# A change to a kernel

A Trainium2 kernel in Tile. Each change is traced through the code before it is run; then its result is given, and at the end why.

## The inputs

From the reference program:

~~~python
D_MODEL = 1024
BATCH = 1
SEQ = 1024
DEPTH = 1
EPS = 1e-6
POOL_WINDOWS = (2, 4, 8, 16)
N_POOL_GROUPS = len(POOL_WINDOWS)
POOL_WIDTH = D_MODEL // 2
POOL_GC = POOL_WIDTH // N_POOL_GROUPS
HEAD_DIM = 64
N_Q_HEADS = (D_MODEL // 2) // HEAD_DIM
N_KV_HEADS = 2
GROUP = N_Q_HEADS // N_KV_HEADS
ATTN_WIDTH = N_Q_HEADS * HEAD_DIM
KV_WIDTH = N_KV_HEADS * HEAD_DIM
WINDOW = 128
BLOCK = 128
NEG_INF = -1e30
ROPE_THETA = 500000.0
ROT_DIM = HEAD_DIM // 4
N_BRANCHES = 2
GATE_WIDTH = N_BRANCHES * D_MODEL
IN_SPLITS = (POOL_WIDTH, POOL_WIDTH + ATTN_WIDTH, POOL_WIDTH + ATTN_WIDTH + KV_WIDTH,
             POOL_WIDTH + ATTN_WIDTH + 2 * KV_WIDTH)
IN_WIDTH = POOL_WIDTH + ATTN_WIDTH + 2 * KV_WIDTH + GATE_WIDTH
D_FF = 4 * D_MODEL
kernel_name = "hybrid_pool_swa_sink_gated_block"
_drawn_inputs = setup_inputs
def setup_inputs(seed: int = 0) -> dict:
    key = jax.random.key(seed)
    ks = jax.random.split(key, 16)
    nrm = jax.random.normal
    f32 = jnp.float32
    def gain(k):
        return 1.0 + 0.1 * nrm(k, (DEPTH, D_MODEL), f32)
    return {
        "x": nrm(ks[0], (BATCH, SEQ, D_MODEL), f32),
        "g_mix_pre": gain(ks[1]),
        "w_in": nrm(ks[2], (DEPTH, D_MODEL, IN_WIDTH), f32) * D_MODEL ** -0.5,
        "b_in": 0.02 * nrm(ks[3], (DEPTH, IN_WIDTH), f32),
        "w_pool": nrm(ks[4], (DEPTH, N_POOL_GROUPS, POOL_GC, POOL_GC), f32) * POOL_GC ** -0.5,
        "pool_scale": 1.0 + 0.1 * nrm(ks[5], (DEPTH, POOL_WIDTH), f32),
        "attn_sinks": 0.5 * nrm(ks[6], (DEPTH, N_Q_HEADS), f32),
        "w_branch_pool": nrm(ks[7], (DEPTH, POOL_WIDTH, D_MODEL), f32) * POOL_WIDTH ** -0.5,
        "w_branch_attn": nrm(ks[8], (DEPTH, ATTN_WIDTH, D_MODEL), f32) * ATTN_WIDTH ** -0.5,
        "w_out": nrm(ks[9], (DEPTH, D_MODEL, D_MODEL), f32) * D_MODEL ** -0.5,
        "g_mix_post": gain(ks[10]),
        "g_mlp_pre": gain(ks[11]),
        "w_up": nrm(ks[12], (DEPTH, D_MODEL, D_FF), f32) * D_MODEL ** -0.5,
        "w_down": nrm(ks[13], (DEPTH, D_FF, D_MODEL), f32) * D_FF ** -0.5,
        "g_mlp_post": gain(ks[14]),
    }
def setup_inputs(seed=0):
    import zlib
    import numpy as np
    out = dict(_drawn_inputs(seed))
    spreads = {}
    factors = {'b_in': 3.3, 'attn_sinks': 8.0}
    for name, (base, spread) in spreads.items():
        noise = np.random.default_rng([zlib.crc32(name.encode()), seed]).standard_normal(out[name].shape)
        drawn = base * np.exp(spread * noise) if base else spread * noise
        out[name] = __import__('jax').numpy.asarray(drawn.astype(out[name].dtype))
    for name, factor in factors.items():
        out[name] = (out[name] * factor).astype(out[name].dtype)
    return out
~~~

## The kernel

This version passes the check below. Parts that the changes do not touch are left out, as marked.

~~~python
import numpy as np
from contextlib import ExitStack, nullcontext
import concourse.bass as bass
import concourse.tile as tile
from concourse import mybir
from concourse._compat import with_exitstack
F32 = mybir.dt.float32
F32R = mybir.dt.float32r
AF = mybir.ActivationFunctionType
ALU = mybir.AluOpType
AX = mybir.AxisListType
P = 128
S = 1024
# ... lines 14 to 24 left out
NF = F // P
# ... lines 26 to 40 left out
def block_kernel(ctx: ExitStack, tc, xt, x, consts, vecs, sinks, b_qkv, g_post, g_mlp, g_mlp_post,
# ... lines 42 to 53 left out
    def nm(s):
        cnt[0] += 1
        return f"{s}_{cnt[0]}"
    def stage(shape):
        return st.tile([P] + shape, F32, tag="st", name=nm("st"))
# ... lines 59 to 62 left out
    ga_ = ctx.enter_context(tc.tile_pool(name="ga", bufs=6))
    ap_pool = tc.tile_pool(name="ap", bufs=1)
    ap_ = ap_pool.__enter__()
    def at(tag, bufs, shape, dt=F32):
        return ap_.tile([P] + shape, dt, tag=tag, name=nm(tag), bufs=bufs)
    def bank(tag, shape=None):
        return psum["pool"].tile([P] + (shape or [512]), F32, tag=tag, name=nm(tag), bufs=psum["bufs"][tag])
    def small(n=8, tag="sm"):
        return sp.tile([P, n], F32, tag=tag, name=nm(tag))
    def flat(t):
        return t.rearrange("p a b -> p (a b)")
    def f32(ap):
        return ap.bitcast(F32)
    def split(hi, lo, src, eng=dve, first=None):
        if first is None:
            act.copy(hi, src)
        else:
            first.tensor_copy(hi, src)
        return eng.tensor_tensor(lo, src, f32(hi), ALU.subtract)
# ... lines 82 to 138 left out
    xpool = tc.tile_pool(name="xp", bufs=16, side="right", reuse_waits="tile")
# ... lines 140 to 169 left out
    for k in range(NK):
# ... lines 171 to 190 left out
        q = wslot([2, 512]) if k < 6 else ga_.tile([P, 2, 512], F32R, tag="ga", name=nm("wq"))
        if k % 2 == 0:
            wkv.append(ga_.tile([P, 2, 2, 256], F32R, tag="ga", name=nm("wkv")))
# ... lines 194 to 303 left out
    def score(n, g):
# ... lines 305 to 309 left out
        s4 = scores[n][:, :, 2 * g:2 * g + 2, :]
# ... lines 311 to 321 left out
    def score_prev(n, g):
        s4, other = prev.pop((n, g))
# ... lines 324 to 343 left out
    def attend_t(n):
        s8 = scores.pop(n)
        pt = [at("s4", 4, [NH, P], F32R) for _ in range(2)]
        bs = bank("sc", [2, 4, P])
# ... lines 348 to 403 left out
    class Pairs:
# ... lines 405 to 415 left out
        def operand(self, p, i):
            r0, r1_ = self.raw[2 * p], self.raw.get(2 * p + 1)
            if i in (5, 6, 3):
                if p not in self.sums:
                    self.sums[p] = ga_.tile([P, 2, 4, P], F32, tag="ga", name=nm("ws"))
                    dve.tensor_tensor(self.sums[p][:, 0], r1_[:, :4], r1_[:, 4:], ALU.add)
                src, s2 = self.sums[p][:, 0], self.sums[p][:, 1]
# ... lines 423 to 442 left out
            t = self.sums[p] = ga_.tile([P, 2, 4, P], F32, tag="ga", name=nm("ws"))
# ... lines 444 to 457 left out
        def mm(self, b, p, i, kts=range(4), after=False):
# ... lines 459 to 502 left out
        def rest(self, p, f1, b6, b7, b5, done=(), then=None, b4=None):
# ... lines 504 to 535 left out
        return ga_.tile([P] + shape, F32R, tag="ga", name=nm("ar"))
    def half(p, i):
        if i == 1:
            gt.f0[p] = ga_.tile([P, S], F32, tag="ga", name=nm("f0"))
# ... lines 540 to 562 left out
    def wb_mm(gi):
        whi, wlo = wb[gi]
        t = ga_.tile([P, D], F32, tag="ga", name=nm("wt"))
        bs = [bank("mm") for _ in range(2)]
# ... lines 567 to 579 left out
    def others():
# ... lines 581 to 601 left out
        steps = [(p, i) for p in spilled + (6, 7) for i in (1, 2)]
        for j, (p, i) in enumerate(steps[:16]):
# ... lines 604 to 607 left out
            if i == 1:
                gt.load(2 * steps[j + 4][0])
# ... lines 610 to 631 left out
    def chain_steps(gis):
        for gi in gis:
            f, step = chains[gi]
            w = WINDOWS[gi]
            if gi % 2 == 0:
                t = g32([S])
            elif 2 * step < w:
                t = ga_.tile([P, S], F32, tag="ga", name=nm("t"))
            elif gi == 1:
# ... lines 641 to 643 left out
            dve.tensor_tensor(t[:, step:], f[:, step:], f[:, :S - step], ALU.add)
            dve.tensor_copy(t[:, :step], f[:, :step])
            if step == 1:
                chain_u.append((gi, f))
            chains[gi] = t, 2 * step
# ... lines 649 to 655 left out
    def pool_diff(gi):
        w, (t, step) = WINDOWS[gi], chains.pop(gi)
        dve.scalar_tensor_tensor(t[:, :w - 1], t[:, :w - 1], 1.0 * w, cst[:, C_CNT:C_CNT + w - 1], ALU.mult, ALU.mult)
        nc.gpsimd.dma_start(t, u_dram[gi], accum_op=ALU.add)
        pool_raw[gi] = t
    def pool_split(gi, tile_):
        hi, lo = ysp[gi] = [flat(tile_([2, 512])) for _ in range(2)]
# ... lines 663 to 665 left out
    def gate_first(f, b):
        act.copy(f, b)
# ... lines 668 to 679 left out
    def gate_close_third(m, f, b):
        act.copy(f[:, :512], b)
        gate_close(m, f)
    def gate_result():
        return flat(yy.tile([P, 2, 512], F32, tag="y", name=nm("z")))
# ... lines 685 to 687 left out
    def load_x(kt, place):
        for k in (kt, 4 + kt):
            t = place()
            nc.sync.dma_start(t, xt[k])
            raw_x.setdefault(kt, []).append(t)
# ... lines 693 to 702 left out
    def split_gate(kt, place):
        for names, src in zip((("T1", "T3"), ("T4", "T2")), raw_x.pop(kt)):
            hi, lo = place(), place()
            split(flat(hi), flat(lo), src)
            for i, n in enumerate(names):
                gt.X[n][kt] = hi[:, i, :], lo[:, i, :]
    for kt in range(4):
        for n, (k, th) in (("B11", (kt, 0)), ("B21", (4 + kt, 0)), ("B22", (4 + kt, 1))):
            gt.X[n][kt] = xs_[k][th]
    LOW, HIGH = range(4), range(4, 8)
    with tc.manual_schedule(engines={mybir.EngineType.PE, mybir.EngineType.DVE, mybir.EngineType.Activation}):
# ... lines 714 to 737 left out
        wps = stage([4, P])
# ... lines 739 to 752 left out
        split(wpt[:, 0], wpt[:, 1], wps)
        wpts.append(wpt)
        fill(3.7)
        for n in range(NT):
# ... lines 757 to 796 left out
            fill({5: 2.0, 6: 2.6, 7: 0.0}.get(n, 0.6))
            if n + 3 < NT:
                post_qkv(n + 3)
            if n == 4:
                load_x(0, lambda: at("qkv", 3, [S]))
                gt.load(16, at("qkv", 3, [NK, P]))
# ... lines 803 to 819 left out
    psum["pool"] = ctx.enter_context(tc.tile_pool(name="ps", bufs=4, space=bass.MemoryType.PSUM,
                                                reuse_waits="tile"))
    psum["bufs"] = {"at": 4, "mm": 4}
    gp_pool = tc.tile_pool(name="gp", bufs=17, reuse_waits="tile")
    gp = gp_pool.__enter__()
    def g32(shape):
        return gp.tile([P] + shape, F32, tag="g", name=nm("g"))
    def gr(shape):
        return gp.tile([P] + shape, F32R, tag="g", name=nm("gr"))
    def g_place():
        return g32([S])
    def load_f0(p):
        f = gt.f0[p] = ga_.tile([P, S], F32, tag="ga", name=nm("f0")) if 1 <= p <= 7 else g32([S])
        nc.sync.dma_start(f, f_spill(p))
        if p not in (6, 7):
            nc.gpsimd.dma_start(f[:, :512], f_spill(p)[:, 512:], accum_op=ALU.add)
    def xp_tile(shape):
        return xp.tile([P] + shape, F32R, tag="x", name=nm("wx"))
    def load_pair_of(p):
        gt.load(2 * p)
        gt.load(2 * p + 1, xp.tile([P, NK, P], F32, tag="x", name=nm("r1")) if p < 6 and p % 2 == 0 else g32([NK, P]))
    with tc.manual_schedule(engines={mybir.EngineType.PE, mybir.EngineType.DVE, mybir.EngineType.Activation,
                                     mybir.EngineType.SP}):
        load_x(1, g_place)
        load_x(2, g_place)
        gt.m1(6, bank("mm"), ga_.tile([P, S], F32, tag="ga", name=nm("f0")))
        gt.split37(8, wslot)
        gt.split56(8, wslot)
        gt.m1(7, bank("mm"), ga_.tile([P, S], F32, tag="ga", name=nm("f0")))
# ... lines 849 to 859 left out
        held = g32([2, 512])
        b3 = {p: bank("at") for p in (8, 9)}
        gt.mm(b3[8], 8, 3)
        act.copy(held[:, 0, :], b3[8])
        gt.operand(9, 4)
        gt.mm(b3[9], 9, 3)
        act.copy(held[:, 1, :], b3[9])
        split_gate(1, lambda: gr([2, 512]))
        load_x(3, lambda: flat(yy.tile([P, 2, 512], F32, tag="y", name=nm("xr"))))
        scale_gate(2)
        act.activation(warm, r1[:, :1], AF.Sigmoid)
        late_banks = {(p, i): bank(t) for p, i, t in ((8, 6, "mm"), (8, 7, "mm"), (8, 5, "at"), (8, 4, "at"),
                                                      (9, 6, "mm"), (9, 7, "mm"), (9, 5, "at"), (9, 4, "at"))}
# ... lines 873 to 890 left out
    def early_sums(p):
        f1 = f1s[p] = gate_result()
        u2, v7 = gt.f0[p][:, 512:], f1[:, :512]
# ... lines 894 to 898 left out
        dve.tensor_tensor(f1[:, 512:], v7, b5, ALU.add)
# ... lines 900 to 909 left out
    def attn_hi(name, o, tile_):
        attn[name] = hi, _ = tile_([2, 512]), tile_([2, 512])
        act.copy(flat(hi), flat(attn_raw[o]))
    def attn_lo(name, o):
        hi, lo = attn[name]
        dve.tensor_tensor(flat(lo), flat(attn_raw[o]), flat(f32(hi)), ALU.subtract)
# ... lines 916 to 920 left out
    def attn_diff(o, other):
        t = attn_raw[o]
        act.activation(flat(t), flat(t), AF.Identity, scale=-1.0)
        nc.gpsimd.dma_start(t, attn_src(*other), accum_op=ALU.add)
    def attn_sum(dst, a, b):
        d, a, b = (flat(attn_raw[o]) for o in (dst, a, b))
# ... lines 927 to 933 left out
    MANUAL = {mybir.EngineType.PE, mybir.EngineType.DVE, mybir.EngineType.Activation,
              mybir.EngineType.Pool}
    V, U = slice(512, 1024), slice(0, 512)
    with tc.manual_schedule(engines=MANUAL):
# ... lines 938 to 942 left out
        gt.mm(gt.chain[0], 0, 6, after=True)
        act.copy(gt.f0[0][:, V], gt.chain[0])
        gt.split56(1, xp_tile)
        gt.m5(0, bank("at"))
# ... lines 947 to 949 left out
        gt.mm(gt.chain[0], 0, 7, after=True)
        gt.split37(1, wslot)
        for p in range(1, 7):
# ... lines 953 to 957 left out
            chain_steps(STEPS.get(p, ()))
# ... lines 959 to 961 left out
            f0, f1 = gt.f0.pop(p - 1), gate_result()
            act.copy(f1[:, V], b)
            dve.tensor_tensor(f1[:, V], f1[:, V], e, ALU.add)
# ... lines 965 to 969 left out
            act.copy(gt.f0[p][:, V], c)
# ... lines 971 to 976 left out
            act.copy(f1[:, U], b)
            dve.tensor_tensor(f1, f1, rb, ALU.mult)
# ... lines 979 to 984 left out
            gate_sigmoid(2 * p - 1, f1)
            dve.tensor_tensor(f0, f0, rb, ALU.mult)
            if p == 6:
                attn_hi("B11", (0, 0), yp_tile)
            gt.split37(p + 1, wslot)
            gate_sigmoid(2 * p - 2, f0)
            gt.m5(p, bank("at"))
# ... lines 992 to 996 left out
            if p == 6:
                attn_lo("B11", (0, 0))
                attn_diff((0, 0), (1, 0))
    def gate_load(m):
        t = g32([S])
# ... lines 1002 to 1005 left out
    def ba_load(p):
        t = ba_raw[p] = stage([NK, P])
        nc.sync.dma_start(t[:, :4], w_ba[2 * p])
        nc.sync.dma_start(t[:, 4:6], w_ba[2 * p + 1][:, 2:])
    def ba_sum(p):
        q = ba_sums[p] = stage([NK, P])
        nc.sync.dma_start(flat(q), s_dram[p])
# ... lines 1013 to 1015 left out
    def ba_put(p, items, hi, lo):
        for j, i in enumerate(items):
            ba_w[p, i] = tuple(t[:, 2 * j:2 * j + 2] for t in (hi, lo))
    def ba_split(p):
        for a, b, items in ((0, 4, (1, 2)), (4, 6, (4,))):
            t = wslot([2, b - a, P])
            split(flat(t[:, 0]), flat(t[:, 1]), flat(ba_raw[p][:, a:b]))
            ba_put(p, items, t[:, 0], t[:, 1])
    def ba_sums_hi(p):
        hi = wslot([NK, P])
        act.copy(flat(hi), flat(ba_sums[p]))
        ba_sums[p] = ba_sums[p], hi
    def ba_sums_lo(p):
        q, hi = ba_sums.pop(p)
        lo = wslot([NK, P])
        dve.tensor_tensor(flat(lo), flat(q), flat(f32(hi)), ALU.subtract)
        ba_put(p, (5, 6, 3, 7), hi, lo)
    def ba_mm(b, p, i, after=False):
        w, xo = ba_w.pop((p, i)), attn[OPERAND[i]]
        for kt in range(2):
            for j, (wh, xh) in enumerate(PASSES):
                pe.matmul(b, w[wh][:, kt, :], xo[xh][:, kt, :], start=not after and kt == 0 and j == 0,
                          stop=kt == 1 and j == 2, skip_group_check=after)
    def ba_m1(p):
        ba_first[p], ba_chain[p] = bank("at"), bank("mm")
        ba_mm(ba_first[p], p, 1)
        act.copy(ba_chain[p], ba_first[p])
    def ba_m2(p):
        b, z = ba_first.pop(p), ba_z[p][0]
        ba_mm(b, p, 2, after=True)
        dve.tensor_tensor(z[:, U], z[:, U], b, ALU.mult)
    def ba_m6(p):
        ba_f[p] = ga_.tile([P, S], F32, tag="ga", name=nm("fv"))
        ba_mm(ba_chain[p], p, 6, after=True)
        act.copy(ba_f[p][:, U], ba_chain[p])
    def ba_m5(p):
        ba_fifth[p] = bank("at")
        ba_mm(ba_fifth[p], p, 5)
    def ba_m7(p):
        f, z = ba_f[p][:, V], ba_z[p][1]
        ba_mm(ba_chain[p], p, 7, after=True)
        act.copy(f, ba_chain[p])
# ... lines 1058 to 1061 left out
        ba_mm(b, p, 4, after=True)
# ... lines 1063 to 1065 left out
        ba_mm(b, p, 3, after=True)
        dve.tensor_tensor(f, f, b, ALU.add)
        dve.tensor_tensor(z[:, V], z[:, V], f, ALU.mult)
    with tc.manual_schedule(engines=MANUAL):
        c, e, f0 = gt.chain.pop(6), gt.fifth.pop(6), gt.f0.pop(6)
        f1, g0, g1 = gate_result(), gt.f0.pop(7), g32([S])
        u2, b6 = g0[:, V], bank("at")
# ... lines 1073 to 1077 left out
        act.copy(f1[:, V], c)
        dve.tensor_tensor(f1[:, V], f1[:, V], e, ALU.add)
        gt.operand(7, 4)
        gt.mm(c, 6, 4, after=True)
        dve.tensor_tensor(u2, u2, b6, ALU.add)
        attn_block("B21", (0, 1), yp_tile)
        act.copy(f1[:, U], c)
        gt.mm(e, 6, 3, after=True)
        dve.tensor_tensor(f1, f1, rb, ALU.mult)
        ba_split(0)
        gate_sigmoid(13, f1)
        b7, b5 = bank("mm"), bank("at")
# ... lines 1090 to 1100 left out
        gt.mm(b7, 7, 4, after=True)
# ... lines 1102 to 1108 left out
        gt.mm(b5, 7, 3, after=True)
# ... lines 1110 to 1116 left out
        for p in range(4):
# ... lines 1118 to 1138 left out
            if p == 0:
                attn_block("T4", (0, 1), yp_tile)
                attn_block("B22", (1, 1), ar)
# ... lines 1142 to 1162 left out
    def split_half(tile_, src):
        t = tile_([2, 512])
        split(t[:, 0, :], t[:, 1, :], src)
        return t[:, 0, :], t[:, 1, :]
    def merged(m):
        zp = zm[m]
        first, second = zp[:, :512], zp[:, 512:]
        if m < 4:
            if m % 2 == 0:
                s3raw.append(ga_.tile([P, 2, 512], F32, tag="ga", name=nm("s3")))
            Am["A11"][m] = split_half(gr, first)
            dve.tensor_tensor(s3raw[m // 2][:, m % 2, :], first, second, ALU.subtract)
        else:
            k = m - 4
            s2, s1 = zm[k][:, :512], zm[k][:, 512:]
            Am["A12"][k] = split_half(ar, first)
            dve.tensor_tensor(s1, second, s1, ALU.subtract)
            dve.tensor_tensor(s2, s2, s1, ALU.add)
# ... lines 1181 to 1185 left out
    def wo_split(name, c, src, tile_):
        hi, lo = tile_(name + "h"), tile_(name + "l")
        split(hi, lo, flat(src))
# ... lines 1189 to 1191 left out
    def wo_raw(name, c, tile_):
        h, j = {"B11": (0, 0), "B12": (0, 1), "B21": (1, 0), "B22": (1, 1)}[name]
# ... lines 1194 to 1196 left out
    def wo_add(t, name, c):
        h, j = {"B11": (0, 0), "B12": (0, 1), "B21": (1, 0), "B22": (1, 1)}[name]
        nc.gpsimd.dma_start(t, wo_rows(c, h, j), accum_op=ALU.add)
# ... lines 1200 to 1205 left out
    def bp_load(m):
        wraw_of[m] = stage([4, P])
        nc.sync.dma_start(wraw_of[m], wbp_dram[m])
    def bp_split(m):
        t = wslot([2, 4, P])
        w_of[m] = t[:, 0], t[:, 1]
        split(*w_of[m], wraw_of.pop(m))
    def bp_mul(m):
# ... lines 1214 to 1218 left out
        zm.append(zp)
    b11 = {}
    with tc.manual_schedule(engines=MANUAL):
# ... lines 1222 to 1225 left out
        for m in range(8):
# ... lines 1227 to 1242 left out
            if m == 1:
                q1 = [wo_raw("B11", c, wraw) for c in range(2)]
                for c in range(2):
                    wo_add(q1[c], "B12", c)
            if m in (4, 5):
                b11[m - 4] = wo_raw("B11", m - 4, stage)
            if m in (5, 6):
                wo_split("B11", m - 5, b11[m - 5], wo_early)
    xpool.__exit__(None, None, None)
    xqpool = tc.tile_pool(name="xq", bufs=4, side="right", reuse_waits="tile")
    xq = xqpool.__enter__()
    opool = tc.tile_pool(name="wo", bufs=12, side="right", reuse_waits="tile")
# ... lines 1255 to 1259 left out
    b21 = [wo_raw("B21", c, stage) for c in range(2)]
# ... lines 1261 to 1273 left out
    def wo_mm(bs, a, w, after=False):
        for t in range(4):
            for k in range(4):
                for j, (ah, wh) in enumerate(PASSES):
                    pe.matmul(bs[t], Am[a][k][ah][:, t * P:(t + 1) * P], Wm[w][k][wh],
                              start=not after and k == 0 and j == 0, stop=k == 3 and j == 2, skip_group_check=after)
            yield t
    osq = sp.tile([P, 2, NT], F32, tag="osq", name="osq", bufs=1)
    nsq = sp.tile([P, NT], F32, tag="nsq", name="nsq", bufs=1)
    orr = sp.tile([P, NT], F32, tag="orr", name="orr", bufs=1)
    ort = sp.tile([P, 7, NT], F32, tag="ort", name="ort", bufs=1)
# ... lines 1285 to 1300 left out
    def load_res(n):
        xres[n] = g32([D])
# ... lines 1303 to 1309 left out
    raw = [None] * 4
    def tr_block(th, k):
        b = bank("at", [4, P])
        for i in range(4):
            pe.transpose(b[:, i, :], hs[4 * th + i][:, k * P:(k + 1) * P], ident)
        return flat(b)
    def build_first(kt, h):
        if h == 0:
            raw[kt] = g32([2, 512])
# ... lines 1319 to 1324 left out
        X["B21" if h else "B11"][kt] = t
    def tr_second(kt):
        return tr_block(1, kt), tr_block(1, 4 + kt)
    def build_second(kt, b12, b22):
        tmp = ga_.tile([P, 2, 512], F32, tag="ga", name=nm("tt"))
# ... lines 1330 to 1332 left out
        act.activation(t3, b12, AF.Identity, scale=g1)
        dve.scalar_tensor_tensor(r11, b12, g1, r11, ALU.mult, ALU.subtract)
        dve.scalar_tensor_tensor(t2, b22, g2, r11, ALU.mult, ALU.subtract)
        dve.scalar_tensor_tensor(t3, b22, g2, t3, ALU.mult, ALU.subtract)
        t = ar([2, 512])
        act.activation(t[:, 0, :], b22, AF.Identity, scale=g2)
        dve.scalar_tensor_tensor(t[:, 1, :], b22, g2, f32(t[:, 0, :]), ALU.mult, ALU.subtract)
        X["B22"][kt] = t
        both_splits("T3", "T2", kt, tmp)
        dve.tensor_tensor(r21, r21, t2, ALU.subtract)
    def both_splits(n1, n2, kt, src):
        hi, lo = (yy.tile([P, 2, 512], F32R, tag="y", name=nm(n1)) if kt == 0 else
                  fp.tile([P, 2, 512], F32R, tag="T", name=nm(n1)) for _ in range(2))
        split(flat(hi), flat(lo), flat(src))
        for i, n in enumerate((n1, n2)):
# ... lines 1348 to 1350 left out
    def up_close_first(f, b):
        act.activation(f, b, AF.Relu)
    f_odd = {}
    def up_close0(m, f):
        act.activation(f[:, 512:], f[:, 512:], AF.Relu)
        act.activation(f, f, AF.Square)
        def store():
            g = f_odd.pop(m + 1)
# ... lines 1359 to 1387 stand in the diff
    def up_close1(m, f):
        act.activation(f, f, AF.Relu)
        up_square(m, f)
    def up_square(m, f):
        act.activation(f, f, AF.Square)
        f_odd[m] = f
        nc.scalar.dma_start(f_dram[m // 2][:, 2:4, :], f.rearrange("p (a b) -> p a b", b=512))
    def up_close_third(m, f, b):
# ... lines 1396 to 1400 left out
    up = Pairs(w_up, up_big, lambda: g32([S]), up_close_first, up_close0, up_close1, up_close_third)
    X = up.X
    with tc.manual_schedule(engines=MANUAL):
        bp_mul(7)
        bm = [bank("mm") for _ in range(4)]
        merged(7)
        q3 = [wo_raw("B12", c, wraw) for c in range(2)]
        for c in range(2):
            wo_add(q3[c], "B22", c)
        for t in wo_mm(bm, "A11", "B11"):
            if t == 0:
                wo_split("B21", 0, b21[0], wo_tile)
            elif t == 1:
                wo_split("B21", 1, b21[1], wo_tile)
            else:
                wo_split("Q1", t - 2, q1[t - 2], wo_tile)
                wo_add(q1[t - 2], "B22", t - 2)
            ct[4 + t] = xq.tile([P, D], F32, tag="x1", name=nm("c2"))
            act.copy(ct[4 + t][:, :512], bm[t])
        flip(gpost_b[:, 512:], gpost_b[:, 512:])
        def s12(k):
            hi, lo = gr([D]), gr([D])
            split(hi, lo, zm[k])
            Am["S2"][k] = hi[:, :512], lo[:, :512]
            Am["S1"][k] = hi[:, 512:], lo[:, 512:]
        b22 = [wo_raw("B22", c, stage) for c in range(2)]
# ... lines 1427 to 1429 left out
        for t in wo_mm(bm, "A12", "B21", True):
            ct[t] = yy.tile([P, D], F32, tag="y", name=nm("c1"))
            act.copy(ct[t][:, :512], bm[t])
            sum4(t)
        for c in range(2):
            wo_split("B22", c, b22[c], wo_tile)
        ba = [bank("at") for _ in range(4)]
        for t in wo_mm(ba, "S1", "Q1"):
            act.copy(ct[4 + t][:, 512:], ba[t])
            Am["A22"][t] = split_half(ar, zm[4 + t][:, 512:])
            if t < 2:
                wo_split("Q2", t, q1[t], wo_tile)
                wo_add(q1[t], "B21", t)
# ... lines 1443 to 1448 left out
        bm = [bank("mm") for _ in range(4)]
        for t in wo_mm(bm, "S2", "Q2"):
            u = ct[4 + t]
            dve.tensor_tensor(u[:, :512], u[:, :512], bm[t], ALU.subtract)
            nc.gpsimd.dma_start(u[:, 512:], u[:, :512], accum_op=ALU.add)
# ... lines 1454 to 1458 left out
    CORE = {mybir.EngineType.PE, mybir.EngineType.DVE, mybir.EngineType.Activation}
    with tc.manual_schedule(engines={mybir.EngineType.PE}):
        for n in range(4):
            load_res(n)
        for t in wo_mm(ba, "S4", "B22", True):
# ... lines 1464 to 1479 left out
        bm = [bank("mm") for _ in range(4)]
# ... lines 1481 to 1511 left out
    fpool = tc.tile_pool(name="fp", bufs=12, side="right", reuse_waits="tile")
    fp = fpool.__enter__()
    NP = NF // 2
    NF0 = 7
    A_OF = {1: 0, 7: 1, 2: 2, 4: 3, 5: 4, 6: 5, 3: 6}
    B_OF = {"B11": (0, 0), "B12": (0, 1), "B21": (1, 0), "B22": (1, 1)}
    NS = NF // 4
    w_rows = w_dn.rearrange("(s k h) p n -> s h p k n", k=2, h=2)
    f_rows = f_dram.rearrange("(s k) p c n -> s c p k n", k=2)
    early_raw, opers = {}, {}
    def f_block(c, s_):
        return f_rows[s_, c]
    def w_block(name, s_):
        h, dj = B_OF[name]
        return w_rows[s_, h][:, :, dj * 512:(dj + 1) * 512]
    def m1_late(p):
        up.m1(p, bank("mm"), bcp.tile([P, S], F32, tag="bc", name=nm("f0")) if p < 6 else None)
# ... lines 1529 to 1531 left out
    with tc.manual_schedule(engines={mybir.EngineType.PE}):
# ... lines 1533 to 1583 left out
    def load_pair(p):
        up.load(2 * p)
        up.load(2 * p + 1, g32([NK, P]))
    load_pair(1)
    up.rest(0, ga_.tile([P, S], F32, tag="ga", name="f1_first"), b6, b7, bank("at"), done=(6, 7),
            b4=bank("mm"))
    for p in range(1, NP):
        first = p < NF0
        last = p == NP - 1
        for i in (6, 5, 7, 4, 3) if first else (1, 6, 2, 7, 5, 4, 3) if last else (1, 6, 2, 5, 7, 4, 3):
            up.operand(p, i)
        if p == NP - 1:
            for s_, (ft, wt) in ((0, (stage([2, 512]), stage([2, 512]))), (1, (stage([2, 512]), g32([2, 512]))),
                                 (2, (g32([2, 512]), g32([2, 512])))):
                nc.sync.dma_start(ft, f_block(A_OF[1], s_))
                nc.sync.dma_start(wt, w_block("B11", s_))
                early_raw[s_] = ft, wt
            fo = wslot([2, 512]), wslot([2, 512])
            split(*fo, early_raw[0][0])
            wo_ = gr([2, 512]), gr([2, 512])
            split(*wo_, early_raw[0][1])
            opers[1, 0] = fo, wo_
        if p < NP - 1:
            load_pair(p + 1)
        if last:
            up.m1(p, bank("at"))
        elif first:
            up.start(p, bank("mm"))
            up.m6(p)
        else:
            up.m1(p, bank("at"), chain=bank("mm"))
        if p > 1:
            up.m4(p - 1)
        if last:
            b6 = bank("at")
            up.mm(b6, p, 6)
        elif not first:
# ... lines 1621 to 1623 left out
        stores.pop(0)()
        if last:
            up.rest(p, g32([S]), b6, bank("mm"), bank("at"), done=(6,))
            stores.pop(0)()
            continue
        if not first:
            up.m2(p)
        up.m5(p, bank("at"))
        up.m7(p, g32([S]))
    flush()
    gfin_b = bcast(g_mlp_post, D)
    fpool.__exit__(None, None, None)
    gp_pool.__exit__(None, None, None)
    xqpool.__exit__(None, None, None)
    yp_pool.__exit__(None, None, None)
    rpool = tc.tile_pool(name="rp", bufs=24, side="right", reuse_waits="tile")
# ... lines 1640 to 1646 stand in the diff
        return raw_tile_of([2, 512])
    sq = sp.tile([P, 2, NT], F32, tag="fsq", name="fsq", bufs=1)
    rr = sp.tile([P, NT], F32, tag="frr", name="frr", bufs=1)
    junk = dl.tile([P, 512], F32, tag="junk", name="junk", bufs=1)
    res, xf = {}, {}
    def resident(name, s_):
        t = rp.tile([P, 2, 512], F32, tag="w", name=nm(name))
        nc.sync.dma_start(t, w_block(name, s_))
        res[name, s_] = t
    def streamed(name, s_):
# ... lines 1657 to 1663 stand in the diff
        else:
            ft = stage([2, 512]) if (i, s_) == (1, 3) else raw_tile()
            nc.sync.dma_start(ft, f_block(A_OF[i], s_))
            if i == 1:
# ... lines 1668 to 1691 stand in the diff
        else:
# ... lines 1693 to 1718 stand in the diff
        split(*w2, tt)
        w1, f1 = [ar([4, 256]) for _ in range(2)], [wslot([4, 256]) for _ in range(2)]
# ... lines 1721 to 1759 stand in the diff
            for j, (fh, wh) in enumerate(PASSES):
                pe.matmul(bs[t], fo[fh][:, k2, t * P:(t + 1) * P], wo_[wh][:, k2, :],
                          start=not after and s2 == 0 and k2 == 0 and j == 0,
                          stop=(s2, k2) == last[:2] and j == 2, skip_group_check=after)
    def fin_sq(n, dj, v):
        squared.append(act.activation(junk, v, AF.Square, scale=ROOT_D, accum_out=sq[:, dj, n:n + 1]))
    def fin_gain(dj, o, v):
        dve.tensor_tensor(o, v, gfin_b[:, dj * 512:(dj + 1) * 512], ALU.mult)
    def fin_half(n, dj, v):
        fin_sq(n, dj, v)
        fin_gain(dj, v, v)
    squared = []
    def read_x1(n, t):
        nc.sync.dma_start(flat(t), x1_dram[n])
        with tc.issue_after(squared[-1].ins):
            act.activation(flat(t), flat(t), AF.Identity, scale=ort[:, 4, n:n + 1])
        xf[n] = t
# ... lines 1777 to 1783 stand in the diff
        q = ort[:, 5, :]
        dve.reciprocal(ort[:, 4, :], r1)
        dve.tensor_tensor(q, r1, r1, ALU.mult)
        dve.scalar_tensor_tensor(q, q, EPS, nsq, ALU.mult, ALU.add)
        dve.scalar_tensor_tensor(ort[:, 6, :], q, EPS, q, ALU.mult, ALU.mult)
    def add_eps(ns, dj):
        dve.tensor_tensor(sq[:, dj, ns], sq[:, dj, ns], ort[:, 6, ns], ALU.add)
    def fin_out(n, hv):
        if n not in xf:
            read_x1(n, stage([2, 512]))
        for dj in (1, 0):
            o = xf[n][:, dj, :]
            dve.scalar_tensor_tensor(o, hv[dj][n % 4], rr[:, n:n + 1], o, ALU.mult, ALU.add)
            (nc.scalar if dj and n == NT - 1 else nc.sync).dma_start(out[n][:, dj * 512:(dj + 1) * 512], o)
    def last_tile(i, n, b, order):
        t = n - 4
        sums = small(2, "sq")
        b2 = bank("at", [256])
        for h, o in ((0, b[:, :256]), (1, b2)):
            c = slice(h * 256, (h + 1) * 256)
            for s2, k2, _ in order:
                fo, wo_ = opers[i, s2]
                for j, (fh, wh) in enumerate(PASSES):
                    pe.matmul(o, fo[fh][:, k2, t * P:(t + 1) * P], wo_[wh][:, k2, c],
                              start=h == 1 and k2 == 0 and j == 0, stop=k2 == 1 and j == 2, skip_group_check=h == 0)
# ... lines 1809 to 1815 left out
        s, ms, r, t2 = (small()[:, :1] for _ in range(4))
        act.activation(s, sums[:, 1:2], AF.Sqrt, bias=e)
        dve.scalar_tensor_tensor(c11[t], u[t], -0.5, gfin_b[:, :512], ALU.mult, ALU.mult)
        dve.tensor_tensor(ms, sums[:, 1:2], e, ALU.add)
        dve.reciprocal(r, s)
        dve.scalar_tensor_tensor(t2, r, r, ms, ALU.mult, ALU.mult)
        dve.scalar_tensor_tensor(t2, t2, 3.0, r, ALU.subtract, ALU.mult)
        xo = flat(xf[n])
        for q, a, b_, h in ((nc.scalar, 512, 1024, v[t]), (nc.sync, 0, 256, c11[t][:, :256]),
# ... lines 1825 to 1856 stand in the diff
            dve.scalar_tensor_tensor(v[t], v[t], -0.5, gfin_b[:, 512:], ALU.mult, ALU.mult)
            add_eps(slice(4, NT), 1)
            for n in range(4, NT):
# ... lines 1860 to 1924 stand in the diff
                dve.tensor_tensor(u[t], u[t], bs[t], ALU.add)
                fin_sq(n, 0, u[t])
                fin_gain(0, c11[t], u[t])
                rsqrt_sum(rr[:, n:n + 1], sq[:, 0, n:n + 1], sq[:, 1, n:n + 1])
# ... lines 1929 to 1934 stand in the diff
    f = np.float32
    c = np.ascontiguousarray
    w_in, b_in = a["w_in"][0], a["b_in"][0]
    q = w_in[:, 512:1024].reshape(D, NH, HD)[:, HEAD_ORDER, :].reshape(D, 512)
    bq = b_in[512:1024].reshape(NH, HD)[list(HEAD_ORDER)].reshape(512)
    def fm(w, nm_):
        kk = w.shape[0] // P
# ... lines 1942 to 1979 left out
def kernel(**inputs):
# ... lines 1981 to 1984 left out
    for name, arr in _layout(inputs):
        arrays[f"in_{name}_dram"] = np.ascontiguousarray(arr)
        args.append(nc.dram_tensor(f"in_{name}_dram", arr.shape, F32, kind="ExternalInput").ap())
    x1 = nc.dram_tensor("x1_dram", (NT, P, D), F32, kind="Internal").ap()
    spill = nc.dram_tensor("spill_dram", (28, P, S), F32, kind="Internal").ap()
# ... lines 1990 to 1992 left out
    with tile.TileContext(nc) as tc:
        block_kernel(tc, *args, x1, spill, wbp, fd, out)
    r = run_bass_kernel_spmd(nc, [arrays], core_ids=[0])
    return r.results[0]["out_0_dram"].reshape(1, S, D)
~~~

## The check

Each version is built for the chip and then run in the instruction-level simulator with its race detector on. The run must end, and the outputs must be finite and agree with the reference within bounds. A version can fail by a data race, a semaphore race, a deadlock, NaN or inf, wrong values, a read of memory that it has not written, or a refusal by the build. The simulator fills memory that was never written with NaN and refuses most reads of bytes that still belong to an earlier tile. Tile gives a tile its slot at its first write; tiles of one tag take their slots in the order in which the code first writes them, while other ready work may be reordered; a deadlock over slots is found when the kernel is built.

## Change 1, to the kernel above

~~~diff
--- before.py
+++ after.py
@@ -1359,29 +1359,31 @@
             t = g32([2, 512])
             s2 = t[:, 1, :]
             s4 = (g32([S]) if m < 2 * NF0 else bcp.tile([P, S], F32, tag="bc", name=nm("s4")))[:, :512]
-            dve.tensor_tensor(t[:, 0, :], f[:, 512:], g[:, 512:], ALU.add)
+            dve.tensor_tensor(t[:, 0, :], f[:, 512:], g[:, 512:], ALU.subtract)
             dve.tensor_tensor(t[:, 1, :], t[:, 0, :], f[:, :512], ALU.subtract)
             dve.tensor_tensor(f[:, 512:], f[:, :512], f[:, 512:], ALU.subtract)
-            dve.tensor_tensor(s4, g[:, :512], t[:, 1, :], ALU.subtract)
+            dve.tensor_tensor(s4, g[:, :512], t[:, 1, :], ALU.add)
             fd = f_dram[m // 2]
             q = nc.sync if m < NF - 2 else nc.scalar
             if m // 2 % 2 == 0:
-                dve.tensor_tensor(s2[:, 256:], s2[:, :256], s2[:, 256:], ALU.subtract)
-                s2_even.append(s2)
+                for s in (t[:, 0, :], s2):
+                    dve.tensor_tensor(s[:, 256:], s[:, :256], s[:, 256:], ALU.subtract)
+                s_even.append(t)
             else:
-                a = s2_even.pop()
-                e = g32([3, 256])
-                dve.tensor_tensor(e[:, 1, :], s2[:, 256:], a[:, 256:], ALU.subtract)
-                dve.tensor_tensor(e[:, 0, :], e[:, 1, :], a[:, :256], ALU.add)
-                dve.tensor_tensor(e[:, 2, :], s2[:, :256], e[:, 1, :], ALU.subtract)
-                q.dma_start(e_dram(m // 4), e)
+                t0 = s_even.pop()
+                for k, s in enumerate((t[:, 0, :], s2)):
+                    a, e = t0[:, k, :], g32([3, 256])
+                    dve.tensor_tensor(e[:, 1, :], s[:, 256:], a[:, 256:], ALU.subtract)
+                    dve.tensor_tensor(e[:, 0, :], e[:, 1, :], a[:, :256], ALU.add)
+                    dve.tensor_tensor(e[:, 2, :], s[:, :256], e[:, 1, :], ALU.subtract)
+                    q.dma_start(e_dram(5 + k, m // 4), e)
             q.dma_start(fd[:, 4:6, :], t)
             q.dma_start(fd[:, 0:2, :], f.rearrange("p (a b) -> p a b", b=512))
             q.dma_start(fd[:, 6, :], s4)
         stores.append(store)
-    stores, s2_even = [], []
-    def e_dram(s_):
-        return spill[s_][:, :768].rearrange("p (a b) -> p a b", b=256)
+    stores, s_even = [], []
+    def e_dram(i, s_):
+        return spill[NS * (i - 5) + s_][:, :768].rearrange("p (a b) -> p a b", b=256)
     def flush():
         while stores:
             stores.pop()()
@@ -1640,7 +1642,7 @@
     rp = rpool.__enter__()
     dl = ctx.enter_context(tc.tile_pool(name="dl", bufs=16, reuse_waits="tile"))
     def acc4(name):
-        return [dl.tile([P, 512], F32, tag="acc", name=nm(name), bufs=12) for _ in range(4)]
+        return [dl.tile([P, 512], F32, tag="acc", name=nm(name), bufs=8) for _ in range(4)]
     def raw_tile_of(shape):
         return dl.tile([P] + shape, F32, tag="raw", name=nm("raw"), bufs=4)
     def raw_tile():
@@ -1657,7 +1659,6 @@
         t = raw_tile()
         nc.sync.dma_start(t, w_block(name, s_))
         return t
-    behind = []
     def operands(i, s_):
         if i == 1 and s_ in early_raw:
             ft, wt = early_raw[s_]
@@ -1668,24 +1669,11 @@
                 resident("B11", s_)
                 if s_ - 3 in early_raw:
                     resident("B11", s_ - 3)
-                wt = res["B11", s_]
-            elif i == 5:
-                resident("B12", s_)
-                wt = res["B11", s_]
-                dve.tensor_tensor(wt, res["B12", s_], wt, ALU.subtract)
-            elif i == 2:
-                wt = streamed("B21", s_)
-            elif i == 3:
-                resident("B22", s_)
-                wt = res["B22", s_]
-            elif i == 6:
-                wt = res["B11", s_]
-            elif i == 7:
-                wt = res["B12", s_]
-            else:
-                wt = res["B21", s_]
-        if i == 6:
-            quarters(s_, ft, wt)
+            wt = (streamed("B21", s_) if i == 2 else streamed("B22", s_) if i == 3 else
+                  res["B12" if i == 7 else "B11", s_])
+        if i in HALVED:
+            quarters(i, s_, ft, wt)
+            nc.gpsimd.dma_start(wt, w_block("B22" if i == 5 else "B21", s_), accum_op=ALU.add)
             return
         if i == PRODUCTS[-1] and s_ >= NS - 2:
             fo, wo_ = ([rp.tile([P, 2, 512], F32R, tag="w", name=nm("hold")) for _ in range(2)] for _ in range(2))
@@ -1693,26 +1681,25 @@
             fo = wslot([2, 512]), wslot([2, 512])
             wo_ = ar([2, 512]), ar([2, 512])
         split(*fo, ft)
-        behind[:] = [split(*wo_, wt)]
+        split(*wo_, wt)
+        if i == 3:
+            w12 = res["B12", s_]
+            dve.tensor_tensor(w12, w12, wt, ALU.add)
         opers[i, s_] = fo, wo_
-    def differences(s_):
-        b11, b12, b22 = (res[n, s_] for n in ("B11", "B12", "B22"))
-        dve.tensor_tensor(b11, b22, b11, ALU.subtract)
-        w = halved(b11)
-        dve.tensor_tensor(b12, b22, b12, ALU.subtract)
+    def first_sum(s_):
+        w11 = res["B11", s_]
+        dve.tensor_tensor(w11, w11, res["B12", s_], ALU.add)
+    def quarter_sums(s_):
+        w = halved(res["B11", s_])
         tt = res["T", s_] = rp.tile([P, 4, 256], F32, tag="w", name=nm("T"))
         dve.tensor_tensor(tt[:, 0:2, :], w[:, 1::2, :], w[:, 0:2, :], ALU.subtract)
         dve.tensor_tensor(tt[:, 2, :], w[:, 3, :], tt[:, 0, :], ALU.subtract)
         dve.tensor_tensor(tt[:, 3, :], w[:, 2, :], tt[:, 2, :], ALU.subtract)
-    def last_weights(s_):
-        wt = res["B21", s_]
-        with tc.issue_after(behind[0].ins):
-            dve.tensor_tensor(wt, wt, res["B11", s_], ALU.subtract)
     def halved(t):
         return t.rearrange("p k (a b) -> p (k a) b", b=256)
-    def quarters(s_, ft, wt):
+    def quarters(i, s_, ft, wt):
         fs, w = raw_tile_of([3, 256]), halved(wt)
-        nc.sync.dma_start(fs, e_dram(s_))
+        nc.sync.dma_start(fs, e_dram(i, s_))
         tt = res.pop(("T", s_))
         f2, w2 = [wslot([3, 256]) for _ in range(2)], [ar([4, 256]) for _ in range(2)]
         split(*f2, fs)
@@ -1721,39 +1708,48 @@
         for k in (slice(2, 4), slice(0, 1)):
             split(w1[0][:, k, :], w1[1][:, k, :], w[:, k, :])
         split(*f1, halved(ft))
-        opers[6, s_] = f1, f2, w1, w2
+        opers[i, s_] = f1, f2, w1, w2
     PARTS = {1: (0, 0, 2, 0), 2: (0, 2, 2, 2), 3: (1, 2, 2, 3), 4: (0, 3, 3, 3), 5: (1, 0, 3, 0), 6: (1, 1, 3, 2),
              7: (0, 1, 3, 1)}
     ONTO = {2: (0, 0), 3: (0, 1), 4: (2, 0)}
     part = {}
     def block_of(t4, r, j):
         return t4[:, r:r + 2, j * 256:j * 256 + 256]
-    def quarters_mm(s_):
-        o = opers[6, s_]
-        order = (5, 6, 1, 7, 3, 2, 4) if s_ == 0 else (5, 6, 3, 1, 7, 2, 4)
+    def quarters_mm(i, s_):
+        o = opers[i, s_]
+        onto = ONTO if i == 6 else {}
+        order = (5, 6, 3, 1, 7, 2, 4)
         if s_ == 0:
-            for q in (5, 6, 1, 7, 3, 2, 4):
-                part[q] = bank("mm" if q in ONTO else "at", [2, 256])
-                if q in ONTO:
+            order = (5, 6, 1, 7, 3, 2, 4) if i == 5 else (5, 6, 1, 3, 7, 2, 4)
+            mine, other = ("at", "mm") if i == 5 else ("mm", "at")
+            for q in order:
+                part[q] = bank(other if q in ONTO else mine, [2, 256])
+                if q in onto:
                     act.copy(part[q], block_of(u4, *ONTO[q]))
         for q in order:
             fs, fk, ws, wk = PARTS[q]
             for t in range(2):
                 for j, (fh, wh) in enumerate(PASSES):
                     pe.matmul(part[q][:, t, :], o[fs][fh][:, fk, t * P:(t + 1) * P], o[ws][wh][:, wk, :],
-                              start=q not in ONTO and (s_, t, j) == (0, 0, 0), stop=(s_, t, j) == (NS - 1, 1, 2),
-                              skip_group_check=q in ONTO)
-    def quarters_close():
+                              start=q not in onto and (s_, t, j) == (0, 0, 0), stop=(s_, t, j) == (NS - 1, 1, 2),
+                              skip_group_check=q in onto)
+    def quarters_close(i):
         (a, c), (d, e) = ([h[:, k] for k in range(2)] for h in (stage([2, 2, 256]), stage([2, 2, 256])))
+        t4 = u4 if i == 6 else v4
+        w = block_of(t4, 2, 1)
         act.copy(a, part[1])
         dve.tensor_tensor(c, a, part[6], ALU.add)
         dve.tensor_tensor(e, c, part[5], ALU.add)
-        w = block_of(u4, 2, 1)
-        dve.tensor_tensor(w, w, part[5], ALU.add)
-        dve.tensor_tensor(d, c, part[7], ALU.add)
+        if i == 6:
+            dve.tensor_tensor(w, w, part[5], ALU.add)
+            dve.tensor_tensor(d, c, part[7], ALU.add)
+        else:
+            dve.tensor_tensor(d, c, part[7], ALU.add)
+            dve.tensor_tensor(w, d, part[5], ALU.add)
         for q, s in ((3, e), (2, a), (4, d)):
-            dve.tensor_tensor(block_of(u4, *ONTO[q]), s, part[q], ALU.add)
-        behind[:] = [dve.tensor_tensor(w, w, d, ALU.add)]
+            dve.tensor_tensor(block_of(t4, *ONTO[q]), s, part[q], ALU.add)
+        if i == 6:
+            dve.tensor_tensor(w, w, d, ALU.add)
     def down_mm(i, s_, bs, after, order, last=(NS - 1, 1)):
         for s2, k2, t in order:
             fo, wo_ = opers[i, s2]
@@ -1777,7 +1773,7 @@
     def load_x1(n):
         read_x1(n, rp.tile([P, 2, 512], F32, tag="w", name=nm("xf")))
     def square_x1(n):
-        t = flat(raw_tile())
+        t = flat(stage([2, 512]))
         nc.sync.dma_start(t, x1_dram[n])
         act.activation(t, t, AF.Square, scale=ROOT_D, accum_out=nsq[:, n:n + 1])
     def scaled_eps():
@@ -1825,32 +1821,25 @@
                             (nc.scalar, 256, 512, c11[t][:, 256:])):
             dve.scalar_tensor_tensor(xo[:, a:b_], h, t2, xo[:, a:b_], ALU.mult, ALU.add)
             q.dma_start(out[n][:, a:b_], xo[:, a:b_])
-    PRODUCTS = (1, 5, 2, 3, 6, 7, 4)
+    PRODUCTS = (1, 3, 5, 2, 6, 7, 4)
+    HALVED = (5, 6)
     LATE = 3
     LATE_ORDER = ([(5, 0), (5, 1), (6, 0), (7, 0)], [(6, 1), (7, 1)], [(5, 2), (6, 2), (7, 2)],
                   [(4, 3), (5, 3), (6, 3), (7, 3)])
     steps = [(i, s_) for i in PRODUCTS for s_ in range(NS)]
-    u4 = dl.tile([P, 4, 512], F32, tag="u4", name="u4", bufs=1)
-    u, v, c11, c12 = [u4[:, t, :] for t in range(4)], acc4("v"), acc4("c11"), acc4("c12")
-    banks = {}
+    u4, v4 = (dl.tile([P, 4, 512], F32, tag=n, name=n, bufs=1) for n in ("u4", "v4"))
+    u, v = ([t4[:, t, :] for t in range(4)] for t4 in (u4, v4))
+    c11, c12 = acc4("c11"), acc4("c12")
     AHEAD = 2
-    for j in range(1, AHEAD):
-        operands(*steps[j])
-    def given(i):
-        return tc.manual_schedule(engines={mybir.EngineType.DVE}) if i in (6, 7, 4) else nullcontext()
-    def ahead(j):
-        if j + AHEAD < len(steps):
-            with given(steps[j + AHEAD][0]):
-                operands(*steps[j + AHEAD])
     def after_sixth(t):
-        dve.tensor_tensor(c12[t], c12[t], u[t], ALU.add)
-        dve.tensor_tensor(v[t], v[t], u[t], ALU.add)
+        dve.tensor_tensor(c12[t], c12[t], u[t], ALU.subtract)
+        dve.tensor_tensor(v[t], v[t], u[t], ALU.subtract)
         fin_half(t, 1, c12[t])
         if t == 3:
             add_eps(slice(0, 4), 1)
             rsqrt_sum(rr[:, 0:4], sq[:, 0, 0:4], sq[:, 1, 0:4], 4)
     def after_seventh(t, b):
-        dve.tensor_tensor(v[t], v[t], b, ALU.add)
+        dve.tensor_tensor(v[t], v[t], b, ALU.subtract)
         dve.tensor_tensor(u[t], u[t], b, ALU.add)
         fin_sq(4 + t, 1, v[t])
         if t == 3:
@@ -1860,65 +1849,65 @@
                 load_x1(n)
         else:
             fin_gain(1, v[t], v[t])
-    for j, (i, s_) in enumerate(steps):
-        if (i, s_) == (3, NS - AHEAD):
-            for s2 in range(NS):
-                differences(s2)
-        if i == 6:
-            if s_ < NS - 1:
-                ahead(j)
-                quarters_mm(s_)
+    TAGS = {1: ("at",) * 4, 3: ("mm",) * 4, 2: ("mm", "at", "at", "at"), 7: ("at", "mm", "mm", "mm"),
+            4: ("mm", "at", "at", "at")}
+    banks = {}
+    def down_step(j, i, s_):
+        last = s_ == NS - 1
+        if i in HALVED and last:
+            with tc.manual_schedule(engines=CORE):
+                quarters_mm(i, s_)
+                quarters_close(i)
+        if i == 2 and last:
+            down_mm(i, s_, banks[i], False, [(s_, k2, t) for k2 in range(2) for t in range(4)])
+            for t in range(4):
+                dve.tensor_tensor(c11[t], u[t], banks[i][t], ALU.add)
+        if j + AHEAD < len(steps):
+            operands(*steps[j + AHEAD])
+        if i in HALVED:
+            if not last:
+                quarters_mm(i, s_)
+            if i == 6 and 1 <= s_ < 5:
+                fin_half(s_ - 1, 0, c11[s_ - 1])
+            return
+        if s_ == 0:
+            banks[i] = [bank(tag) for tag in TAGS[i]]
+        bs = banks[i]
+        if (i, s_) != (2, NS - 1) and (i != 4 or s_ < NS - LATE):
+            down_mm(i, s_, bs, False, [(s_, k2, t) for k2 in range(2) for t in range(4)
+                                       if (i, s_, t) != (4, NS - LATE - 1, 3)])
+        if i == 1 and 1 <= s_ < 5:
+            for s2 in (2 * s_ - 2, 2 * s_ - 1):
+                resident("B12", s2)
+        if 4 <= j < 4 + NS:
+            first_sum(j - 4)
+        if i == 3:
+            quarter_sums(s_)
+            square_x1(s_)
+        if i == 2:
+            quarter_sums(s_)
+            if 1 <= s_ < 5:
+                dve.tensor_tensor(c12[s_ - 1], c12[s_ - 1], v[s_ - 1], ALU.add)
+        if i == 7:
+            if s_ < 4:
+                after_sixth(s_)
             else:
-                with tc.manual_schedule(engines=CORE):
-                    quarters_mm(s_)
-                    quarters_close()
-                with tc.issue_after(behind[0].ins):
-                    ahead(j)
-            continue
-        ahead(j)
-        if s_ == 0 and i in (1, 5, 7, 4):
-            tag = "mm" if i in (5, 4) else "at"
-            banks[i] = [bank(tag) for _ in range(4)]
-        bs = banks[{2: 1, 3: 5}.get(i, i)]
-        if i == 5:
-            square_x1(s_)
-        if i != 4 or s_ < NS - LATE:
-            down_mm(i, s_, bs, i in (2, 3), [(s_, k2, t) for k2 in range(2) for t in range(4)
-                                             if (i, s_, t) != (4, NS - LATE - 1, 3)])
-        if i == 7:
-            if s_ == 0:
-                for s2 in range(NS):
-                    resident("B21", s2)
-            with given(i):
-                if s_ < 4:
-                    after_sixth(s_)
-                else:
-                    last_weights(s_ - 4)
-                    fin_out(s_ - 4, (c11, c12))
-            continue
+                fin_out(s_ - 4, (c11, c12))
         if i == 4 and s_ < 4:
-            with given(i):
-                last_weights(s_ + 4)
-                after_seventh(s_, banks[7][s_])
-        if s_ < NS - 1:
-            continue
+            after_seventh(s_, banks[7][s_])
+        if not last:
+            return
         for t in range(4):
             if i == 1:
                 act.copy(u[t], bs[t])
-            elif i == 5:
-                act.copy(v[t], bs[t])
-            elif i == 2:
-                act.copy(c11[t], bs[t])
-                fin_half(t, 0, c11[t])
             elif i == 3:
                 act.copy(c12[t], bs[t])
-            else:
+            elif i == 4:
                 n = 4 + t
                 late = [(s2, k2, t2) for s2, t2 in LATE_ORDER[t] for k2 in range(2)]
                 if t == 3:
                     down_mm(i, s_, bs, False, late[:-2], late[-3])
-                    with tc.manual_schedule(engines={mybir.EngineType.PE, mybir.EngineType.DVE,
-                                                     mybir.EngineType.Activation}):
+                    with tc.manual_schedule(engines=CORE):
                         last_tile(i, n, bs[t], late[-2:])
                     continue
                 down_mm(i, s_, bs, False, late)
@@ -1929,6 +1918,11 @@
                 fin_out(n, (c11, v))
         if i == 2:
             scaled_eps()
+    with tc.manual_schedule(engines={mybir.EngineType.DVE}):
+        for j in range(1, AHEAD):
+            operands(*steps[j])
+        for j, step in enumerate(steps):
+            down_step(j, *step)
     rpool.__exit__(None, None, None)
 def _layout(inputs):
     a = {k: np.asarray(v) for k, v in inputs.items()}
~~~

### Trace

1. Hunks in order.
 - `store()`: `t[:,0]` becomes f−g, `s4` becomes g+`t[:,1]`. Both halves of `t` are quartered, with two `e` tiles (tag "g") per odd block. `e_dram(i, s_)` covers spill rows 0..15.
 - `acc4`: 12 bufs become 8. `behind` goes.
 - `operands`: 5 and 6 are halved, with an accumulating DMA into `res["B11"]`. Product 3 adds B22 into B12.
 - `differences` and `last_weights` go; `first_sum` and `quarter_sums` come.
 - `quarters`, `quarters_mm` and `quarters_close` take `i`, with `v4` as the target for 5.
 - `square_x1` uses tag "st".
 - The driver has new product order, signs and `TAGS`; everything is under a DVE manual schedule, with CORE nested in it.

2. Algebra, A side. With f = (A11, A21) and g = (A12, A22), the stored operands are:
 - slot 4: S1 = A21−A22
 - slot 5: S2 = S1−A11
 - slot 1: S3 = A11−A21
 - slot 6: S4 = A12+S2
 `t[:,0]` reads `f[:,512:]` before the line that overwrites it. `s4` reads `t[:,1]` before the quartering changes it. So no value is taken too late.

3. Algebra, B side, by trip. NS = 32/4 = 8. Product 1 is j 0..7, 3 is 8..15, 5 is 16..23, 2 is 24..31, 6 is 32..39, 7 is 40..47, 4 is 48..55. `operands` runs at j−2.
 - `resident("B12", ...)` at j=1..4 loads 0..7.
 - `first_sum(s)` at j=4+s makes B11+B12. Product 1 split its B11 at s−2. The late B11 copies for s=0,1,2 load with `operands(1,3..5)` at j=1..3, before j=4..6.
 - `operands(3,s)` at j=6+s adds B22 into B12, after `first_sum(s)` has read it at 4+s.
 - `quarter_sums(s)` at 8+s precedes `operands(5,s)` at 14+s, whose DMA adds B22.
 - `quarter_sums(s)` at 24+s precedes `operands(6,s)` at 30+s, whose DMA adds B21. `operands(4,s)` follows at 46+s.
 The weights are thus: P3 B22, P5 B11+B12, P2 B21, P6 B11+B12+B22, P7 B12+B22, P4 the sum of all four.

4. Do these give C? Negating A12, A22, B11 and B22 in the Winograd form gives −C11, C12, −C21, C22. Hence:
 - C11 = P1+P2
 - C12 = P3+P5−P1−P6
 - C21 = P1+P6+P7+P4
 - C22 = P5−P1−P6−P7
 In the code, `c11 = u + banks[2]` is taken at j=31, before P6 enters `u`. `c12` gets P3, then `v`, then minus `u`. `v` is P5 minus `u` minus P7. `u` gets P7, then P4. Every sign agrees.

5. Quarter products. `tt` holds w1−w0, w3−w1, T2 and w2−T2, so Q4 is added. For i=5, C22 is `w = d + part[5]` = Q1+Q6+Q7+Q5, with the other blocks e+Q3, a+Q2, d+Q4. This fills all four blocks of `v4`, first write included. For i=6, `w` gains part[5] and then `d`. The e tiles for S1 follow the same formula as for S2. `e_dram(5+k, m//4)` writes row 8k+s, and `e_dram(i, s_)` reads row 8(i−5)+s: the same row, at most 15 of 28. Other users of spill rows are partly left out, but the printed reads belong to the earlier gate and branch phases.

6. PSUM slots, four "at" and four "mm":
 - 1: 4 at; 3: 4 mm
 - 5: 4 at, 3 mm; 2: 1 mm, 3 at
 - 6: 4 mm, 3 at
 - 7: 1 at, 3 mm; 4: 1 mm, 3 at
 Products 7 and 4 overlap at j=48..51 with exactly 4+4. `last_tile` asks for one more "at" at j=55, and `banks[7][0]` was last read at j=48. There is no shortage.

7. Do the i=6 seeds survive? `act.copy(part[q], ...)` is followed by matmuls without start. The Trainium skill's PSUM page says engine writes leave the bits alone and a later matmul adds only where the bit is set. The seeded banks are "at". Each was last written either by product 2 across 512 columns or by product 5 as two 256-column halves on 128 partitions. In the latter, only t=0, j=0 has start, and t=1 sets its columns afterwards. All bits are set, so the seed is added to. For i=5, `onto` is empty and all seven banks start fresh.

8. Pool "w", 24 slots. B11 8 + B12 8 + T 6 = 22 at j=15, since `operands(5,0)` and `operands(5,1)` have read their T tiles before `quarter_sums(6)` and `quarter_sums(7)` write theirs. The first T set is last read by `operands(5,7)` at j=21; the second begins at j=24. The second T set ends at j=37 and B12 at j=45. Four `xf` at j=51 and eight hold tiles at j=52,53 then take 12 of 16 free slots. 22 of 24 at the peak, never over.

9. Pool "dl", tags "acc", "u4" and "v4": before 12·2+8 KiB, now 8·2+8+8 KiB, both 32 KiB. The eight accumulators are `c11` and `c12`. No growth.

10. Pool "g": each odd block needs one extra `e`. `t0` was already kept alive through its view. At the last pair the printed long holders are three raw and two `gr` tiles, plus `t0`, `t`, two `e`, a raw and two f tiles: 12 of 17. The e tiles release on their own DMA, which waits on nothing later. The hidden parts of `Pairs` could add a few, yet no cycle appears.

11. DVE now runs in code order. Could it wait on itself? At j=31 the c11 sums wait for PE on (2,7), whose operands were split at j=29. At j=23 and j=39 the halved step runs mm and close before the next `operands`. Otherwise split j+2 waits only on matmuls of earlier steps, whose operands are already split. `first_sum(4)` needs DMAs whose slots lie over gp tiles read by `operands(1,1)`, `operands(1,2)` and `down_mm(1,0)`, all earlier. The order closes. Whether a CORE schedule may nest in a DVE one is not in the printed lines.

12. Accumulating DMA. `nc.gpsimd.dma_start(wt, ..., accum_op=ALU.add)` is issued after the quarter splits read `w`. The Trainium skill's DMA page ties accumulation to the GpSimd queue and asks that an accumulate wait for other accesses of its bytes. It is on that queue; `wt` is a tracked tile, so its readers and the next `quarter_sums` are ordered by Tile's semaphores. Both shapes are [128, 2, 512].

13. Statistics. `square_x1` runs at j=8..15 and `scaled_eps` at j=31. `fin_half` on c11 at j=33..36 precedes `rsqrt_sum` at j=43 and every `squared[-1]` use. `c11[t]` is reused at j=55, after `fin_out` at j=44..47. New DVE operands never take two PSUM inputs.

14. Weighing. No fault was found. The riskiest new access is the B22/B21 accumulate into `res["B11", s_]` after each quarter pass. It is closed by the trip order 14+s, 24+s, 30+s, 46+s and by tile tracking. The remaining doubt lies in "g" slots and nested schedules, whose details are left out. The forecast is a pass.

Verdict before the run: it passes the check (chance of passing: 80 in 100).

### Result

The version passed the check.

## Why change 1 passed

A near version deadlocked:

~~~text
DeadlockException: Deadlock detected!
Tile at_1380_8703 (needed by I-8704, InstTensorCopy from kernel.py::1728) is waiting for a slot of tag 'at' of pool 'ps' (bufs=4); all of that tag's slots are held by at_1304_8329, at_1305_8330, at_1306_8331, at_1378_8700.
Tile ar_1360_8627 (needed by I-8631, InstTensorCopy from kernel.py::78) is waiting for a slot of tag 'ga' of pool 'ga' (bufs=6); all of that tag's slots are held by ar_1347_8570, ar_1348_8571, ar_1349_8576, ar_1350_8577, ar_1358_8621, ar_1359_8622.
[cut]
~~~

From that version to this one:

~~~diff
--- before.py
+++ after.py
@@ -1859,4 +1859,8 @@
                 quarters_mm(i, s_)
                 quarters_close(i)
+        if i == 2 and last:
+            down_mm(i, s_, banks[i], False, [(s_, k2, t) for k2 in range(2) for t in range(4)])
+            for t in range(4):
+                dve.tensor_tensor(c11[t], u[t], banks[i][t], ALU.add)
         if j + AHEAD < len(steps):
             operands(*steps[j + AHEAD])
@@ -1870,5 +1874,5 @@
             banks[i] = [bank(tag) for tag in TAGS[i]]
         bs = banks[i]
-        if i != 4 or s_ < NS - LATE:
+        if (i, s_) != (2, NS - 1) and (i != 4 or s_ < NS - LATE):
             down_mm(i, s_, bs, False, [(s_, k2, t) for k2 in range(2) for t in range(4)
                                        if (i, s_, t) != (4, NS - LATE - 1, 3)])
@@ -1899,6 +1903,4 @@
             elif i == 3:
                 act.copy(c12[t], bs[t])
-            elif i == 2:
-                dve.tensor_tensor(c11[t], u[t], bs[t], ALU.add)
             elif i == 4:
                 n = 4 + t
~~~

The easiest place to break is the hand-over from product 2 to product 6. At j=31 `operands(*steps[j + AHEAD])` builds (6,1), and product 6 takes four "ga" slots per step out of six. (6,0) holds four and (6,1) gets two, so the next `ar` tile must wait for `quarters_mm(6, 0)`. That call seeds three "at" banks, while product 2 holds three of the four "at" banks.

In the near version the sums `dve.tensor_tensor(c11[t], u[t], bs[t], ALU.add)` followed those splits in the fixed DVE order. The message shows both ends. `at_1380_8703`, needed by an `InstTensorCopy` (the seed `act.copy(part[q], ...)`), lacks a slot. Its holders are likely product 2's `at_1304_8329` to `at_1306_8331` and one seeded bank. `ar_1360_8627` lacks a "ga" slot, whose holders are likely the four tiles of (6,0) and two of (6,1).

The cycle is: sums behind splits, splits behind (6,0)'s matmuls, matmuls behind seeds, seeds behind the sums. This version places `if i == 2 and last:`, with the matmuls and sums, before `operands`, so the banks are free first. The rule, a slot is freed only after its last reader and a manually scheduled engine keeps code order, comes from the code and the message.

On a chip. No chip run of this version is shown, and a pass in the simulator leaves that open.

The trace in hindsight. The forecast was right. Step 11 came nearest to deciding it: it noted that the c11 sums at j=31 need only operands split at j=29. It is incomplete, though. "Otherwise split j+2 waits only on matmuls of earlier steps" leaves out that (6,1)'s splits, issued at j=31, wait on the matmuls of j=32, which wait through the seeds on "at" banks that the sums free. Step 6 counted banks without their release order against DVE. The result settles the doubts over "g" slots and the nested schedules. Step 10 rested on left-out parts of `Pairs`, step 5 on left-out users of the spill rows, and step 11's slot overlay on placement that is not printed.

To carry over. When an engine is put in fixed code order and operands are prepared ahead, follow each prepared tile's slot wait through the matmuls to their PSUM banks, and check that those of the reads freeing these banks which run on that engine stand earlier on it.
